# A change to a kernel

A Trainium2 kernel in raw Bass. Each change is traced through the code before it is run; then its result is given, and at the end why.

## The inputs

From the reference program:

~~~python
D_MODEL = 1024
BATCH = 1
SEQ = 1024
DEPTH = 2
DEC_BATCH = 8
DEC_SEQ = 16
PAST_LEN = 128
CHUNK = 64
N_MIXERS = 2
N_A = (DEPTH + 1) // 2
N_B = DEPTH // 2
H_A = 4
DK = D_MODEL // (2 * H_A)
DV = D_MODEL // H_A
QK_W = H_A * DK
V_W = H_A * DV
A_PROJ = 2 * QK_W + 2 * V_W + 2 * H_A
GATE_CAP = 15.0
F_BIAS = 3.0
MLP_CHUNK = 128
G_B = 4
MLP_INNER = 2 * D_MODEL
DG = MLP_INNER // G_B
D_FF = -(-8 * D_MODEL // (3 * 256)) * 256
EPS = 1e-6
kernel_name = 'hybrid_mlstm_chunkmlp_stream_step'
_drawn_inputs = setup_inputs
def setup_inputs(seed: int = 0) -> dict:
    key = jax.random.key(seed)
    ks = jax.random.split(key, 24)
    f32 = jnp.float32
    nrm = lambda k, s, sc: jax.random.normal(k, s, f32) * sc
    a_b_gate = jnp.concatenate([
        nrm(ks[8], (N_A, H_A), 0.1),
        F_BIAS + nrm(ks[9], (N_A, H_A), 0.5)], axis=-1)
    return {
        'x_prompt': nrm(ks[0], (BATCH, SEQ, D_MODEL), 1.0),
        'x_sample': nrm(ks[1], (DEC_BATCH, DEC_SEQ, D_MODEL), 1.0),
        'state_C': nrm(ks[2], (DEC_BATCH, N_A, H_A, DV, DK), 0.1),
        'state_n': nrm(ks[3], (DEC_BATCH, N_A, H_A, DK), 0.5),
        'state_m': nrm(ks[4], (DEC_BATCH, N_A, H_A), 0.5),
        'g_mix': 1.0 + nrm(ks[5], (DEPTH, D_MODEL), 0.02),
        'g_ffn': 1.0 + nrm(ks[6], (DEPTH, D_MODEL), 0.02),
        'g_final': 1.0 + nrm(ks[7], (D_MODEL,), 0.02),
        'a_w_in': nrm(ks[10], (N_A, D_MODEL, A_PROJ), D_MODEL ** -0.5),
        'a_b_gate': a_b_gate,
        'a_g_out': 1.0 + nrm(ks[11], (N_A, V_W), 0.02),
        'a_w_out': nrm(ks[12], (N_A, V_W, D_MODEL), V_W ** -0.5),
        'b_w_in': nrm(ks[13], (N_B, D_MODEL, 2 * MLP_INNER), D_MODEL ** -0.5),
        'b_g_v': 1.0 + nrm(ks[14], (N_B, MLP_INNER), 0.02),
        'b_w_s': nrm(ks[15], (N_B, G_B, MLP_CHUNK, MLP_CHUNK), MLP_CHUNK ** -0.5),
        'b_b_s': 1.0 + nrm(ks[16], (N_B, G_B, MLP_CHUNK), 0.02),
        'b_w_out': nrm(ks[17], (N_B, MLP_INNER, D_MODEL), MLP_INNER ** -0.5),
        'f_w_gu': nrm(ks[18], (DEPTH, D_MODEL, 2 * D_FF), D_MODEL ** -0.5),
        'f_w_down': nrm(ks[19], (DEPTH, D_FF, D_MODEL), D_FF ** -0.5),
    }
def setup_inputs(seed=0):
    import zlib
    import numpy as np
    out = dict(_drawn_inputs(seed))
    spreads = {}
    factors = {'g_ffn': 2.974, 'g_final': 2.865, 'a_g_out': 4.658, 'b_g_v': 2.786, 'b_b_s': 5.418}
    for name, (base, spread) in spreads.items():
        noise = np.random.default_rng([zlib.crc32(name.encode()), seed]).standard_normal(out[name].shape)
        drawn = base * np.exp(spread * noise) if base else spread * noise
        out[name] = __import__('jax').numpy.asarray(drawn.astype(out[name].dtype))
    for name, factor in factors.items():
        out[name] = (out[name] * factor).astype(out[name].dtype)
    return out
~~~

## The kernel

This version passes the check below. Parts that the changes do not touch are left out, as marked.

~~~python
from contextlib import ExitStack
import concourse.bass as bass
import concourse.mybir as mybir
from concourse.alu_op_type import AluOpType as ALU
ACT = mybir.ActivationFunctionType
F32 = mybir.dt.float32
F32R = mybir.dt.float32r
AX_X = mybir.AxisListType.X
P = 128
D = 1024
KD = D // P
SEQ = 1024
DEC_B, DEC_S = 8, 16
NT = (SEQ + DEC_B * DEC_S) // P
NP = SEQ // P
TOK = NT * P
NG = 3
TG = TOK // NG
TPG = NT // NG
H, DK, DV = 4, 128, 256
QK_W, V_W = H * DK, H * DV
A_PROJ = 2 * QK_W + 2 * V_W + 2 * H
CAP = 15.0
INNER = 2 * D
NF = INNER // P
G_B = 4
FPG = NF // G_B
D_FF = 2816
# ... lines 29 to 35 stand in the diff
        self.base = before.end if before else 0
        self.n, self.slots = len(slots), slots
        self.end = self.base + iterations * self.n
        self.back = back
    def count(self, i, u, add=0):
        return i * self.n + (self.base + u + add)
# ... lines 42 to 45 left out
N_FFN = D_FF // (2 * P)
W_GATES = WeightPhase(None, 1, [0], [5])
W_HEADS = WeightPhase(W_GATES, H, [2, 1, 0, 2, 0, 2, 1, 0], [3, 3, 3, 3, 2, 2, 5, 3])
W_FFN0 = WeightPhase(W_HEADS, N_FFN, [2, 1, 0, 2, 1, 0], [3] * 6)
W_BV = WeightPhase(W_FFN0, NF // 4, [2, 1, 0, 1], [3, 2, 3, 2])
W_BU = WeightPhase(W_BV, NF // 4, [2, 1, 0, 1], [3, 2, 3, 2])
W_BO = WeightPhase(W_BU, KD // 2, [2, 0, 2, 0], [2] * 4)
W_FFN1 = WeightPhase(W_BO, N_FFN, [1, 2, 0, 1, 2, 0], [3] * 6)
# ... lines 54 to 64 left out
def build(nc, x_prompt, x_sample, state_C, state_n, state_m, g_mix, g_ffn, g_final,
# ... lines 66 to 69 left out
    with ctx:
        def sb(name, shape, dt=F32, stack=ctx):
            return stack.enter_context(nc.sbuf_tensor(name, shape, dt))
        def sem(name):
            return ctx.enter_context(nc.semaphore(name))
        xT = sb("xT", [P, KD, TOK])
        w_raw = [sb(f"w_raw{r}", [P, KD, P]) for r in range(2)]
        w_hi = [sb(f"w_hi{s}", [P, KD, P], F32R) for s in range(3)]
        w_lo = [sb(f"w_lo{s}", [P, KD, P], F32R) for s in range(3)]
# ... lines 79 to 84 stand in the diff
        with ExitStack() as part:
            xn_hi = sb("xn_hi", [P, KD, TOK], F32R, part)
            xn_lo = sb("xn_lo", [P, KD, TOK], F32R, part)
        with ExitStack() as part:
            x_in = sb("x_in", [P, NT, D], F32, part)
# ... lines 90 to 95 stand in the diff
        with ExitStack() as part:
            def pa(name, shape, dt=F32):
                return sb(name, shape, dt, part)
            sq_a = pa("sq_a", [P, KD, TG])
            ssum_a = pa("ssum_a", [P, TG])
            rstd_a = pa("rstd_a", [P, TG])
# ... lines 102 to 147 left out
        with ExitStack() as part:
            hg_hi = sb("hg_hi", [P, 2, TOK], F32R, part)
            hg_lo = sb("hg_lo", [P, 2, TOK], F32R, part)
# ... lines 151 to 163 stand in the diff
                w_s_in = sb("w_s_in", [P, G_B, P], F32, sub)
            hold_b = sb("hold_b", [P, G_B * P], F32, part)
# ... lines 166 to 178 stand in the diff
        const_ok = sem("const_ok")
        x_loaded = [sem(f"x_loaded{g}") for g in range(NG)]
# ... lines 181 to 183 left out
        raw_loaded = [sem("raw_loaded0"), sem("raw_loaded1")]
# ... lines 185 to 191 stand in the diff
        gt_mm, gt_act, gt_scaled, gt_tr, gate_pe, gate_dve, gate_act = (
# ... lines 193 to 199 left out
        wd_mm, wd_add = sem("wd_mm"), sem("wd_add")
        c_loaded, n_loaded, c_stored = sem("c_loaded"), sem("n_loaded"), sem("c_stored")
# ... lines 202 to 213 stand in the diff
        ln_stat, ln_root, ln_done = sem("ln_stat"), sem("ln_root"), sem("ln_done")
# ... lines 215 to 217 left out
        bu_mm, bu_gelu, bu_gate, bu_bias = sem("bu_mm"), sem("bu_gelu"), sem("bu_gate"), sem("bu_bias")
        ps_hi, ps_lo, ps_in = sem("ps_hi"), sem("ps_lo"), sem("ps_in")
        bo_mm, bo_add = sem("bo_mm"), sem("bo_add")
        yt_pe, yt_act, yt_dve = sem("yt_pe"), sem("yt_act"), sem("yt_dve")
        block = ctx.enter_context(nc.Block())
        def tok(t, g):
            return t[..., g * TG:(g + 1) * TG]
        def tiles(ap):
            return ap.rearrange("p (c t) -> p c t", c=TPG)
        @block.sync
        def _(sp):
            for g in range(NG):
                for c in range(TPG * g, TPG * g + TPG):
                    src = x_prompt[0, c * P:(c + 1) * P, :] if c < NP else x_sample.rearrange("b s d -> (b s) d")
# ... lines 232 to 239 left out
            def load(phase, i, u, src, width=P):
# ... lines 241 to 243 left out
                dst = w_raw[r][:, :, 0:width]
                if len(src.shape) == 2:
                    dst = w_raw[r][:, :, :].rearrange("p k n -> p (k n)")
# ... lines 247 to 261 left out
            with sp.Fori(0, H) as h:
# ... lines 263 to 277 left out
                sp.dma_start(n_prompt[0, 0].rearrange("h (d o) -> h d o", o=1)[bass.ds(h, 1)]
                             .rearrange("a d o -> (a d) o"), c_out[:, 2, 0:1]).then_inc(c_stored, 16)
                sp.wait_ge(t_dve, h * N_DVE + taken(ticket("un")))
                for j in range(2):
                    sp.dma_start(c_to[bass.ds(h, 1), j].rearrange("o v b d -> (o v) b d"), c_nat[:, j, :, :])\
                        .then_inc(c_stored, 16)
                sp.dma_start(n_to[bass.ds(h, 1)].rearrange("o b d -> (o b) d"), n_nat[:, :]).then_inc(c_stored, 16)
            def ffn(layer, phase):
                gu = f_w_gu[layer].rearrange("(k p) n -> p k n", p=P)
                down = f_w_down[layer].rearrange("(k p) n -> k p n", p=P)
                with sp.Fori(0, N_FFN) as i:
                    for c in range(2):
                        load(phase, i, 2 * c, gu[:, :, bass.ds(i * (2 * P) + c * P, P)])
                        load(phase, i, 2 * c + 1, gu[:, :, bass.ds(i * (2 * P) + (D_FF + c * P), P)])
                    for c in range(2):
                        load(phase, i, 4 + c, down[bass.ds(i * 2 + c, 1)].rearrange("o p n -> (o p) n"))
            ffn(0, W_FFN0)
            b_in = b_w_in[0].rearrange("(k p) n -> p k n", p=P)
# ... lines 296 to 302 stand in the diff
                             b_w_s[0, :, 0:DEC_S, 0:DEC_S].rearrange("g t s -> t g s")).then_inc(b_loaded, 16)
            sp.wait_ge(bw_copied, 2)
            def load_gain(q):
                if q >= 2:
                    sp.wait_ge(row_stored[q % 2], 16)
                sp.dma_start(row_buf[q % 2], b_g_v[0:1, q * RQ:(q + 1) * RQ].to_broadcast([P, RQ]))\
                    .then_inc(gv_loaded[q % 2], 16)
            def store_rows(q):
                sp.wait_ge(gv_done, q + 1)
# ... lines 312 to 330 left out
            for c in range(NT):
                sp.wait_ge(yt_act, c + 1)
                sp.wait_ge(yt_dve, c + 1)
                dst = y_prompt[0, c * P:(c + 1) * P, :] if c < NP else y_sample.rearrange("b s d -> (b s) d")
# ... lines 335 to 338 left out
        def _(pool):
            n = 0
            def link(ins):
                nonlocal n
                n += 1
                ins.then_inc(pool_step, 1)
                pool.wait_ge(pool_step, n)
            nc.gpsimd.memset(w_raw[0][:, :, :], 0.0).then_inc(raw_clear, 1)
            link(nc.gpsimd.memset(ident[:, :], 0.0))
            link(nc.gpsimd.affine_select(out=ident[:, :], in_=ident[:, :], compare_op=ALU.not_equal, fill=1.0,
                                         base=0, pattern=[[-1, P]], channel_multiplier=1))
# ... lines 350 to 413 left out
        def _(pe):
            for _ in range(FREE_UNITS - 1):
                pe.drain().then_inc(used, 1)
# ... lines 417 to 426 left out
            def xn(g):
                return (lambda k: tok(xn_hi[:, k, :], g)), (lambda k: tok(xn_lo[:, k, :], g))
# ... lines 429 to 439 stand in the diff
            for c in range(NT):
                if c % TPG == 0:
                    pe.wait_ge(x_loaded[c // TPG], 16 * TPG)
                for half in range(2):
                    t = 2 * c + half
                    if t >= 8:
                        pe.wait_ge(xt_act if half else xt_dve, (t - 8) // 2 + 1)
# ... lines 447 to 451 left out
            pe.wait_ge(xt_dve, 6)
# ... lines 453 to 459 stand in the diff
                ins = unit_piece(W_GATES, 0, g, g)
# ... lines 461 to 489 left out
            with pe.Fori(0, H) as h:
                hi, lo = xn(0)
                for u in range(6):
                    pe.wait_ge(split, W_HEADS.count(h, u, 1))
                    for g in range(NG):
# ... lines 495 to 503 left out
                        if 0 <= n < 9:
                            turn = n
                            if n < 3:
                                pe.wait_ge(a_evac, h * 6 + 3 + n + 1)
                                src = tok(kT[:, :], n)
# ... lines 509 to 603 left out
                pe.wait_ge(split, W_HEADS.count(h, 7, 1))
                for g in range(NG):
                    pe.wait_ge(a_hlo, h * 6 + 2 * g + 2)
                    for j in range(KD):
# ... lines 608 to 610 left out
                        else:
                            pe.wait_ge(wd_add, h * 24 + n - 6 + 1)
                        for a in range(2):
                            ins = passes(bank(n % 6), W_HEADS.slots[6 + a], [j], lambda k: tok(h_hi[:, a, :], g),
# ... lines 615 to 629 stand in the diff
                                pe.wait_ge(gs, i * 6 + g + 1)
                            ins = unit_piece(phase, 2 * c, g, g)
                            ins.then_inc(gm, 1)
                        pe.wait_ge(split, phase.count(i, 2 * c + 1, 1))
                        for g in range(NG):
                            if c == 0:
                                pe.wait_ge(da, i * 24 + 3 + g + 1)
                            else:
# ... lines 638 to 643 stand in the diff
                        for j in range(KD):
                            m = KD * g + j
                            if m < 3:
                                pe.wait_ge(gs, i * 6 + 3 + m + 1)
                            elif m < 6:
                                pe.wait_ge(hf, i * 6 + m + 1)
                            else:
                                pe.wait_ge(da, i * 24 + m + 1)
                            for a in range(2):
                                ins = passes(bank(m % 6), phase.slots[4 + a], [j], lambda k: tok(hg_hi[:, a, :], g),
# ... lines 654 to 686 stand in the diff
            for a, src in enumerate((w_s_in, w_s_smp)):
                for g in range(G_B):
                    ins = pe.transpose(ps[a][:, g * P:(g + 1) * P], src[:, g, :], ident[:, :])
                ins.then_inc(bw_tr, 1)
            pe.wait_ge(mix_ok, 1)
            pe.wait_ge(bv_tok, 12 * (NF // 4))
            for c in range(NT):
                pe.wait_ge(ln_done, c + 1)
                for q in range(4):
# ... lines 696 to 698 left out
                    for k in range(FPG):
                        f = FPG * q + k
                        ins = pe.matmul(ps[t % 8][:, k * P:(k + 1) * P], vs[:, c, f, :], mix[:, c // NP, q, :],
                                        start=True, stop=True)
# ... lines 703 to 708 stand in the diff
                    for g in range(NG):
# ... lines 710 to 712 left out
                        ins.then_inc(bu_mm, 1)
            pe.wait_ge(ps_in, NG * FPG)
            with pe.Fori(0, KD // 2) as i:
                for u in range(4):
                    j, a = u // 2, u % 2
                    pe.wait_ge(split, W_BO.count(i, u, 1))
                    for g in range(NG):
                        if a == 0:
                            pe.wait_ge(bo_add, i * 6 + 3 * j + g + 1)
                        ins = passes(bank(3 * j + g), W_BO.slots[u], range(KD),
                                     lambda k: p_hi[:, TPG * g:TPG * (g + 1), KD * a + k, :],
# ... lines 724 to 757 stand in the diff
                               ps[(2 * c + 1) % 8][:, :].rearrange("p (k t) -> p k t", k=4), ACT.Copy)\
                    .then_inc(xt_act, 1)
# ... lines 760 to 766 stand in the diff
                    act.wait_ge(small_loaded, 32)
                    act.activation(g_bias[:, :], g_bias[:, :], ACT.Copy, scale=1.0 / CAP).then_inc(act_step, 1)
                    act.wait_ge(act_step, 1)
                act.activation(tok(gT[0:2 * H, :], g), bank(g)[0:2 * H, :], ACT.Tanh, bias=g_bias[:, :],
                               scale=1.0 / CAP).then_inc(gt_act, 1)
            act.wait_ge(gt_scaled, 2)
            act.activation(small[:, 1, :, :], small[:, 1, :, :], ACT.Exp, scale=-1.0).then_inc(act_step, 1)
            act.wait_ge(act_step, 2)
            act.activation(small[:, 1, :, :], small[:, 1, :, :], ACT.Ln, bias=ones[:, 0:1]).then_inc(gate_act, 1)
# ... lines 776 to 778 left out
            with act.Fori(0, H) as h:
                for g in range(NG):
                    act.wait_ge(a_mm, h * 18 + g + 1)
                    act.activation(tok(qT[:, :], g), bank(g), ACT.Copy, scale=float(DK) ** -0.5).then_inc(a_evac, 1)
# ... lines 783 to 805 left out
                act.activation(c_smp[:, :, DV], ps[t % 8][:, 0:DEC_B], ACT.Copy).then_inc(t_act, 1)
                t = ticket("cfin")
                act.wait_ge(t_dve, h * N_DVE + taken(ticket("u", NP - 1)))
                act.wait_ge(c_stored, h * 80)
                act.activation(c_out[:, 2, 0:1], state[:, NP, DV:DV + 1], ACT.Copy).then_inc(act_step, 1)
# ... lines 811 to 818 left out
                act.wait_ge(a_fac, h)
# ... lines 820 to 844 stand in the diff
            for c in range(NT):
                for q in range(4):
                    t = 4 * c + q
                    if t % 2:
# ... lines 849 to 851 left out
                        act.activation(vs[:, c, FPG * q:FPG * (q + 1), :],
                                       ps[t % 8][:, :].rearrange("p (f t) -> p f t", f=FPG), ACT.Copy)\
# ... lines 854 to 860 stand in the diff
                g, q = n // FPG, n % FPG
                for f in range(4 * q, 4 * q + 4):
                    ins = act.activation(tiles(tok(p_lo[:, f, :], g)), vs[:, g * TPG:(g + 1) * TPG, f, :], ACT.Copy)
                ins.then_inc(ps_hi, 1)
            p_round(0)
            for n in range(NG * FPG):
# ... lines 867 to 870 left out
                for c in range(TPG * g, TPG * (g + 1)):
# ... lines 872 to 883 stand in the diff
            def link(ins):
                nonlocal n_link
# ... lines 886 to 915 stand in the diff
                                ps[(2 * c) % 8][:, :].rearrange("p (k t) -> p k t", k=4)).then_inc(xt_dve, 1)
# ... lines 917 to 923 stand in the diff
            dve.tensor_scalar(gT[0:2 * H, :], gT[0:2 * H, :], CAP, None, ALU.mult).then_inc(gt_scaled, 1)
            dve.wait_ge(gt_tr, 1)
            link(dve.tensor_copy(gtok[:, :, :].rearrange("p c g -> p (c g)"), ps[3][:, 0:NT * 2 * H]))
# ... lines 927 to 932 left out
            dve.tensor_tensor(lf, lf, tmp, ALU.subtract).then_inc(gate_dve, 1)
            dve.wait_ge(gate_pe, 1)
            link(dve.tensor_copy(bt, ps[4][:, 0:H * NT].rearrange("p (h c) -> p h c", h=H)))
            dve.tensor_tensor(a, ig, bt, ALU.subtract).then_inc(gate_dve, 1)
# ... lines 937 to 978 left out
            with dve.Fori(0, H) as h:
# ... lines 980 to 1070 left out
                ssq, r, t2, std = (nstat[:, k, :] for k in range(4))
# ... lines 1072 to 1084 left out
                for g in range(NG):
                    for j in range(2):
                        t = ticket("ht", 2 * g + j)
                        buf = h_f[:, j * TG:(j + 1) * TG]
                        dve.wait_ge(t_pe, h * NTICK + t + 1)
                        dve.scalar_tensor_tensor(buf, bank(t), g_h[:, j:j + 1], tok(sig_o[:, j, :], g),
                                                 ALU.mult, ALU.mult).then_inc(t_dve, 1)
                        dve.wait_ge(t_dve, h * N_DVE + taken(t))
                        hlink(dve.tensor_copy(tok(h_hi[:, j, :], g), buf))
                        dve.tensor_tensor(tok(h_lo[:, j, :], g), buf, tok(h_hi[:, j, :], g).bitcast(F32),
                                          ALU.subtract).then_inc(a_hlo, 1)
                for n in range(24):
                    g, j = n // KD, n % KD
                    dve.wait_ge(wd_mm, h * 24 + n + 1)
                    dve.tensor_tensor(tok(xT[:, j, :], g), tok(xT[:, j, :], g), bank(n % 6), ALU.add).then_inc(wd_add, 1)
                while step < HS:
# ... lines 1101 to 1117 stand in the diff
                            dve.wait_ge(h_his[layer], i * 6 + m + 1)
                            dve.tensor_tensor(tok(hg_lo[:, c, :], g), buf, tok(hg_hi[:, c, :], g).bitcast(F32),
                                              ALU.subtract).then_inc(h_los[layer], 1)
                    for m in range(24):
                        g, j = m // KD, m % KD
# ... lines 1123 to 1134 stand in the diff
            vrow = vs[:, :, :, :].rearrange("p c f t -> p c (f t)")
            for c in range(NT):
# ... lines 1137 to 1163 left out
            dve.drain().then_inc(bw_copied, 1)
            dve.drain().then_inc(mix_ok, 1)
            for c in range(NT):
# ... lines 1167 to 1172 left out
                for q4 in range(0, 4, 2):
                    t = 4 * c + q4
                    dve.wait_ge(mx_mm, 4 * c + 4)
                    dve.tensor_copy(vs[:, c, FPG * q4:FPG * (q4 + 1), :],
                                    ps[t % 8][:, :].rearrange("p (f t) -> p f t", f=FPG)).then_inc(mx_dve, 1)
            dve.wait_ge(b_mixed, 16)
            dve.wait_ge(mx_act, 2 * NT)
# ... lines 1180 to 1185 stand in the diff
                    piece = vs[:, g * TPG:(g + 1) * TPG, bass.ds(i * 4 + u, 1), :].rearrange("p c o t -> p c (o t)")
                    buf = t_b[:, n % 2, :]
                    gain = gains[:, bass.ds(i * 4 + (G_V + u), 1)]
# ... lines 1189 to 1193 left out
                    else:
                        dve.scalar_tensor_tensor(tiles(buf)[:, 0:2, :], piece[:, 0:2, :], gain,
                                                 pr.to_broadcast([P, 2, P]), ALU.mult, ALU.add)
                        ins = dve.scalar_tensor_tensor(
# ... lines 1198 to 1203 stand in the diff
            for g in range(NG):
                for q4 in range(FPG):
# ... lines 1206 to 1211 left out
            for _ in range(6):
                dve.drain().then_inc(bo_add, 1)
            with dve.Fori(0, KD // 2) as i:
                for n in range(6):
                    j, g = n // 3, n % 3
# ... lines 1217 to 1227 stand in the diff
_OUTS = [(1, SEQ, D), (DEC_B, DEC_S, D), (1, 1, H, DV, DK), (1, 1, H, DK), (1, 1, H),
         (DEC_B, 1, H, DV, DK), (DEC_B, 1, H, DK), (DEC_B, 1, H), (DEC_B, 1, DEC_S, INNER)]
# ... lines 1230 to 1244 left out
~~~

## The check

Each version is built for the chip and then run in the instruction-level simulator with its race detector on. The run must end, and the outputs must be finite and agree with the reference within bounds. A version can fail by a data race, a semaphore race, a deadlock, NaN or inf, wrong values, a read of memory that it has not written, or a refusal by the build. The simulator fills memory that was never written with NaN and refuses most reads of bytes that still belong to an earlier tile. The race detector takes semaphore waits and drains, with what follows from them, as order. Queue order serves between TensorE's matmuls and transposes, except in the row-tile case below; on another engine it does not order a compute instruction's write after an earlier compute instruction's read, whatever the distance. It also counts as data races, when nothing orders them, two engines on one PSUM bank and 32-partition quadrant, reads included; two matmuls from different row tiles of one tiling mode into one bank and quadrant; and two Pool instructions in which different Q7 cores both read or both write the same 16 partitions, the cores being counted from each operand's start partition. A wait on an engine's compute instruction covers its earlier compute instructions. Most reads of SBUF or PSUM bytes last written under another tensor's name are refused, padding included.

## Change 1, to the kernel above

~~~diff
--- before.py
+++ after.py
@@ -29,7 +29,7 @@
 EPS = 1e-6
 BIG = 1e30
 FREE_UNITS = 5
-G_MIX, G_FFN, G_FINAL, G_OUT, G_V, G_ALL = 0, 2 * KD, 4 * KD, 5 * KD, 6 * KD, 6 * KD + NF
+G_OUT, G_MIX, G_FFN, G_FINAL, G_V, G_ALL = 0, KD, 3 * KD, 5 * KD, 6 * KD, 6 * KD + NF
 Q_A, Q_M, Q_WI, Q_EMT, Q_WS, Q_DECAY, NQ = 0, 1, 2, 3, 4, 5, 6
 class WeightPhase:
     def __init__(self, before, iterations, slots, back):
@@ -79,6 +79,7 @@
         ident = sb("ident", [P, P])
         ones = sb("ones", [P, P])
         gains = sb("gains", [P, G_ALL])
+        r_tok = gains[:, 0:NT]
         tri = sb("tri", [P, P])
         tri_s = sb("tri_s", [P, P])
         eps_t = sb("eps_t", [P, 1])
@@ -90,6 +91,7 @@
             gain_rows = sb("gain_rows", [G_ALL, P], F32, part)
         with ExitStack() as part:
             y_out = sb("y_out", [P, NT, D], F32, part)
+            x_gain = sb("x_gain", [P, KD, TOK], F32, part)
         with ExitStack() as part:
             p_lo = sb("p_lo", [P, NF, TOK], F32R, part)
         hold = sb("hold_xn", [P, 2 * KD * TOK])
@@ -151,13 +153,12 @@
             silu = sb("silu", [P, 2, NG, TG], F32, part)
             h_tmp = sb("h_tmp", [P, 2, TG], F32, part)
             sq_f = sb("sq_f", [P, KD, TG], F32, part)
-            ssum_f = sb("ssum_f", [P, TG], F32, part)
-            rstd_f = sb("rstd_f", [P, TG], F32, part)
+            ssum_f = sb("ssum_f", [P, 2, TOK], F32, part)
+            rstd_f = sb("rstd_f", [P, TOK], F32, part)
         with ExitStack() as part:
             vs = sb("vs", [P, NT, NF, P], F32, part)
         with ExitStack() as part:
             p_hi = sb("p_hi", [P, NT, NF, P], F32R, part)
-            mix = sb("mix", [P, 2, G_B, P], F32, part)
             with ExitStack() as sub:
                 bias_b = sb("bias_b", [P, G_B, P], F32, sub)
             with ExitStack() as sub:
@@ -166,13 +167,16 @@
             with ExitStack() as sub:
                 w_s_smp = sb("w_s_smp", [P, G_B, P], F32, sub)
             t_b = sb("t_b", [P, 2, TG], F32, part)
+            with ExitStack() as sub:
+                mix = sb("mix", [P, 2, G_B, P], F32, sub)
+            with ExitStack() as sub:
+                stat = sb("stat", [P, NT, 4, 6], F32, sub)
+                mv = sb("mv", [P, NT, 2], F32, sub)
+                rs_v = sb("rs_v", [P, NT, 2], F32, sub)
+            with ExitStack() as sub:
+                rstd_b = sb("rstd_b", [P, TOK], F32, sub)
         RQ = INNER // 4
         row_buf = [w_s_in[:, :, :].rearrange("p g s -> p (g s)"), t_b[:, :, :].rearrange("p a t -> p (a t)")[:, 0:RQ]]
-        with ExitStack() as part:
-            vs_pad = sb("vs_pad", [P, NT, NF, P], F32, part)
-            stat = sb("stat", [P, NT, 4, 6], F32, part)
-            mv = sb("mv", [P, NT, 2], F32, part)
-            rs_v = sb("rs_v", [P, NT, 2], F32, part)
         ps = [ctx.enter_context(nc.psum_tensor(f"ps{b}", [P, 512], F32)) for b in range(8)]
         def bank(b, n=TG):
             return ps[b % 8][:, 0:n]
@@ -185,7 +189,9 @@
         raw_clear = sem("raw_clear")
         hi_split, split, used = sem("hi_split"), sem("units_split"), sem("units_used")
         squared, summed, mean_sq, rooted = sem("squared"), sem("summed"), sem("mean_sq"), sem("rooted")
-        n_full, n_hi, n_lo = sem("n_full"), sem("n_hi"), sem("n_lo")
+        r_sum, r_root, r_done = sem("r_sum"), sem("r_root"), sem("r_done")
+        r_diag, r_wide, r_ready = sem("r_diag"), sem("r_wide"), sem("r_ready")
+        xn_full, n_full, n_hi, n_lo = sem("xn_full"), sem("n_full"), sem("n_hi"), sem("n_lo")
         dve_step = sem("dve_step")
         act_step = sem("act_step")
         pool_step = sem("pool_step")
@@ -202,12 +208,15 @@
         stored = sem("stored")
         g_mm = [sem(f"g_mm{x}") for x in range(2)]
         u_mm = [sem(f"u_mm{x}") for x in range(2)]
+        g_scaled = [sem(f"g_scaled{x}") for x in range(2)]
+        s_scaled = [sem(f"s_scaled{x}") for x in range(2)]
         g_silu = [sem(f"g_silu{x}") for x in range(2)]
         h_full = [sem(f"h_full{x}") for x in range(2)]
         h_his = [sem(f"h_his{x}") for x in range(2)]
         h_los = [sem(f"h_los{x}") for x in range(2)]
         d_mm = [sem(f"d_mm{x}") for x in range(2)]
         d_add = [sem(f"d_add{x}") for x in range(2)]
+        bv_scaled, bu_scaled = sem("bv_scaled"), sem("bu_scaled")
         bv_mm, bv_gelu, bv_tr, bv_tok = sem("bv_mm"), sem("bv_gelu"), sem("bv_tr"), sem("bv_tok")
         b_loaded, b_mixed = sem("b_loaded"), sem("b_mixed")
         bw_tr, bw_copied, mix_ok = sem("bw_tr"), sem("bw_copied"), sem("mix_ok")
@@ -296,7 +305,7 @@
             with sp.Fori(0, NF // 4) as i:
                 for u in range(4):
                     load(W_BV, i, u, b_in[:, :, bass.ds(i * (4 * P) + (INNER + u * P), P)])
-            sp.wait_ge(bv_tr, 12 * (NF // 4))
+            sp.wait_ge(bv_tr, 2 + 12 * (NF // 4))
             sp.dma_start(w_s_in[:, :, :], b_w_s[0].rearrange("g t s -> t g s")).then_inc(b_loaded, 16)
             for b in range(DEC_B):
                 sp.dma_start(w_s_smp[b * DEC_S:(b + 1) * DEC_S, :, 0:DEC_S],
@@ -429,11 +438,23 @@
             def unit_piece(phase, u, g, b):
                 hi, lo = xn(g)
                 return passes(bank(b), phase.slots[u], range(KD), hi, lo, True, True, g == 0)
-            def norm(n):
-                for g in range(NG):
-                    pe.wait_ge(summed, 3 * n + g + 1)
-                    pe.matmul(bank(6 + g % 2), ones[:, :], (ssum_a if n == 0 else ssum_f)[:, :],
-                              start=True, stop=True).then_inc(mean_sq, 1)
+            def norm0():
+                for g in range(NG):
+                    pe.wait_ge(summed, g + 1)
+                    pe.matmul(bank(6 + g % 2), ones[:, :], ssum_a[:, :], start=True, stop=True).then_inc(mean_sq, 1)
+            def row_sums(n):
+                for c in range(NT):
+                    pe.wait_ge(summed, NG * n + c // TPG + 1)
+                    for half in range(2):
+                        ins = pe.matmul(bank(6, NT)[:, c:c + 1], ssum_f[:, half, c * P:(c + 1) * P], ones[:, 0:1],
+                                        start=half == 0, stop=half == 1)
+                ins.then_inc(r_sum, 1)
+            def widen(k, src):
+                for g in range(NG):
+                    pe.wait_ge(r_diag, NG * k + g + 1)
+                    if g == 2:
+                        pe.wait_ge(r_ready, NG * k + 1)
+                    pe.matmul(bank(7 - g % 2), ones[:, :], src(g), start=True, stop=True).then_inc(r_wide, 1)
             def xn_ready(n, g):
                 pe.wait_ge(n_lo, KD * (NG * n + g + 1))
             pe.wait_ge(const_ok, 1)
@@ -453,7 +474,7 @@
             pe.transpose(ps[2][:, 0:G_ALL], gain_rows[:, :], ident[0:G_ALL, 0:G_ALL]).then_inc(xt_pe, 1)
             pe.wait_ge(xt_dve, NT + 1)
             pe.wait_ge(xt_act, NT)
-            norm(0)
+            norm0()
             pe.wait_ge(split, 1)
             for g in range(NG):
                 xn_ready(0, g)
@@ -615,15 +636,15 @@
                                          lambda k: tok(h_lo[:, a, :], g), a == 0, a == 1,
                                          n == (0, NG * KD - 1)[a])
                         ins.then_inc(wd_mm, 1)
-            def ffn(layer, phase, n):
-                norm(n)
+            def ffn(layer, phase, n, k):
                 gm, um, gs, hf, hl, dm, da = (x[layer] for x in (g_mm, u_mm, g_silu, h_full, h_los, d_mm, d_add))
-                for g in range(NG):
-                    xn_ready(n, g)
-                with pe.Fori(0, N_FFN) as i:
+                def body(i):
+                    first = type(i) is int
                     for c in range(2):
                         pe.wait_ge(split, phase.count(i, 2 * c, 1))
                         for g in range(NG):
+                            if first and c == 0:
+                                xn_ready(n, g)
                             if c == 0:
                                 pe.wait_ge(da, i * 24 + g + 1)
                             else:
@@ -638,6 +659,10 @@
                                 pe.wait_ge(hf, i * 6 + g + 1)
                             ins = unit_piece(phase, 2 * c + 1, g, 3 + g)
                             ins.then_inc(um, 1)
+                            if first and c == 0 and g == 0:
+                                row_sums(n)
+                            if first and c == 0 and g == 1:
+                                widen(k, lambda g: sq_f[:, g, :])
                     pe.wait_ge(split, phase.count(i, 5, 1))
                     for g in range(NG):
                         pe.wait_ge(hl, i * 6 + 3 + g + 1)
@@ -654,33 +679,51 @@
                                              lambda k: tok(hg_lo[:, a, :], g), a == 0, a == 1,
                                              m == (0, NG * KD - 1)[a])
                             ins.then_inc(dm, 1)
-            ffn(0, W_FFN0, 1)
-            norm(2)
-            for g in range(NG):
-                xn_ready(2, g)
-            with pe.Fori(0, NF // 4) as i:
+                body(0)
+                with pe.Fori(1, N_FFN) as i:
+                    body(i)
+            ffn(0, W_FFN0, 1, 0)
+            def v_turn(i, m):
+                pe.wait_ge(bv_gelu, i * 12 + m + 1)
+                if type(i) is not int or m >= 2:
+                    pe.wait_ge(bv_tok, i * 12 + (m - 1))
+                for c in range(TPG):
+                    ins = pe.transpose(bank(6 + m % 2)[:, c * P:(c + 1) * P],
+                                       t_b[:, m % 2, c * P:(c + 1) * P], ident[:, :])
+                ins.then_inc(bv_tr, 1)
+            for _ in range(2):
+                pe.drain().then_inc(bv_tr, 1)
+            for n in range(12):
+                u, g = n // 3, n % 3
+                if g == 0:
+                    pe.wait_ge(split, W_BV.count(0, u, 1))
+                if u == 0:
+                    xn_ready(2, g)
+                if n == 0:
+                    pe.wait_ge(d_add[0], 6 + 24 * N_FFN)
+                if n >= 6:
+                    pe.wait_ge(bv_gelu, n - 6 + 1)
+                unit_piece(W_BV, u, g, n % 6).then_inc(bv_mm, 1)
+                if n == 3:
+                    row_sums(2)
+                if n == 4:
+                    widen(1, lambda g: sq_f[:, g, :])
+                    pe.wait_ge(r_ready, NG * 2)
+                if n >= 5:
+                    for m in range(*((2 * (n - 5), 2 * (n - 5) + 2) if n < 11 else (0, 0))):
+                        if m < n:
+                            v_turn(0, m)
+            v_turn(0, 11)
+            with pe.Fori(1, NF // 4) as i:
                 for u in range(4):
                     pe.wait_ge(split, W_BV.count(i, u, 1))
-                    for g in range(NG + (u == 3)):
+                    for g in range(NG):
                         n = 3 * u + g
-                        if n < 12:
-                            if n < 6:
-                                pe.wait_ge(bv_gelu, i * 12)
-                            else:
-                                pe.wait_ge(bv_gelu, i * 12 + n - 6 + 1)
-                            ins = unit_piece(W_BV, u, g, n % 6)
-                            ins.then_inc(bv_mm, 1)
+                        pe.wait_ge(bv_gelu, i * 12 + (n - 5))
+                        unit_piece(W_BV, u, g, n % 6).then_inc(bv_mm, 1)
                         if n >= 1:
-                            m = n - 1
-                            pe.wait_ge(bv_gelu, i * 12 + m + 1)
-                            if m >= 2:
-                                pe.wait_ge(bv_tok, i * 12 + m - 2 + 1)
-                            else:
-                                pe.wait_ge(bv_tok, i * 12)
-                            for c in range(TPG):
-                                ins = pe.transpose(bank(6 + m % 2)[:, c * P:(c + 1) * P],
-                                                   t_b[:, m % 2, c * P:(c + 1) * P], ident[:, :])
-                            ins.then_inc(bv_tr, 1)
+                            v_turn(i, n - 1)
+                v_turn(i, 11)
             pe.wait_ge(b_loaded, 16 * (1 + DEC_B))
             pe.wait_ge(bv_gelu, 12 * (NF // 4))
             pe.wait_ge(bw_copied, 1)
@@ -703,6 +746,7 @@
                     ins.then_inc(mx_mm, 1)
             pe.wait_ge(mx_act, 2 * NT)
             pe.wait_ge(mx_dve, 2 * NT)
+            widen(2, lambda g: t_b[:, g % 2, :])
             with pe.Fori(0, NF // 4) as i:
                 for u in range(4):
                     pe.wait_ge(split, W_BU.count(i, u, 1))
@@ -724,34 +768,53 @@
                                      lambda k: tok(p_lo[:, KD * a + k, :], g), a == 0, a == 1, g == 0)
                         if a == 1:
                             ins.then_inc(bo_mm, 1)
-            ffn(1, W_FFN1, 3)
-            norm(4)
-            pe.wait_ge(n_full, NG * KD * 5)
+            ffn(1, W_FFN1, 3, 3)
+            pe.wait_ge(d_add[1], 6 + 24 * N_FFN)
             for c in range(NT):
                 for half in range(2):
                     t = 2 * c + half
+                    if t == 6:
+                        row_sums(4)
+                        pe.wait_ge(r_done, 4)
                     if t >= 8:
                         pe.wait_ge(yt_act if half else yt_dve, (t - 8) // 2 + 1)
+                    pe.wait_ge(n_full, KD * (c // TPG + 1))
                     for k in range(4):
                         ins = pe.transpose(ps[t % 8][:, k * P:(k + 1) * P],
-                                           xT[:, 4 * half + k, c * P:(c + 1) * P], ident[:, :])
+                                           x_gain[:, 4 * half + k, c * P:(c + 1) * P], ident[:, :])
                     ins.then_inc(yt_pe, 1)
         @block.scalar
         def _(act):
-            def norm(n):
-                for g in range(NG):
-                    sq = sq_a if n == 0 else sq_f
-                    std = rstd_a if n == 0 else rstd_f
+            def norm0():
+                for g in range(NG):
                     if g:
-                        act.wait_ge(n_lo if n < 4 else n_full, KD * (NG * n + g))
-                    act.activation(sq[:, :, :], tok(xT[:, :, :], g), ACT.Square).then_inc(squared, 1)
-                    act.wait_ge(mean_sq, NG * n + g + 1)
-                    act.activation(std[:, :], bank(6 + g % 2), ACT.Sqrt, bias=eps_t[:, :], scale=1.0 / D)\
+                        act.wait_ge(n_lo, KD * g)
+                    act.activation(sq_a[:, :, :], tok(xT[:, :, :], g), ACT.Square).then_inc(squared, 1)
+                    act.wait_ge(mean_sq, g + 1)
+                    act.activation(rstd_a[:, :], bank(6 + g % 2), ACT.Sqrt, bias=eps_t[:, :], scale=1.0 / D)\
                         .then_inc(rooted, 1)
-                    if n < 4:
-                        for k in range(KD):
-                            act.wait_ge(n_full, KD * (NG * n + g) + k + 1)
-                            act.activation(tok(xn_hi[:, k, :], g), sq[:, k, :], ACT.Copy).then_inc(n_hi, 1)
+                    for k in range(KD):
+                        act.wait_ge(xn_full, KD * g + k + 1)
+                        act.activation(tok(xn_hi[:, k, :], g), sq_a[:, k, :], ACT.Copy).then_inc(n_hi, 1)
+            def norm(n, gain, added, base, late=None):
+                done = 0
+                for g in range(NG):
+                    for k in range(KD):
+                        act.wait_ge(added, base + KD * g + k + 1)
+                        out, says = (xn_hi, n_hi) if n < 4 else (x_gain, n_full)
+                        act.activation(tok(out[:, k, :], g), tok(xT[:, k, :], g), ACT.Copy,
+                                       scale=gains[:, gain + k:gain + k + 1]).then_inc(says, 1)
+                    if late is None or g == NG - 1:
+                        if late is not None:
+                            late()
+                        while done <= g:
+                            if done:
+                                act.wait_ge(summed, NG * n + done)
+                            act.activation(sq_f[:, :, :], tok(xT[:, :, :], done), ACT.Square).then_inc(squared, 1)
+                            done += 1
+                act.wait_ge(r_sum, n if n < 4 else 4)
+                act.activation(r_tok[:, :], bank(6, NT), ACT.Sqrt, bias=eps_t[:, :], scale=1.0 / D)\
+                    .then_inc(r_root, 1)
             for c in range(NT):
                 act.wait_ge(xt_pe, 2 * c + 2)
                 act.activation(xT[:, 4:8, c * P:(c + 1) * P],
@@ -760,7 +823,7 @@
             act.wait_ge(const_ok, 1)
             act.wait_ge(xt_dve, NT + 1)
             act.wait_ge(xt_act, NT)
-            norm(0)
+            norm0()
             for g in range(NG):
                 act.wait_ge(gt_mm, g + 1)
                 if g == 0:
@@ -820,25 +883,19 @@
                 act.wait_ge(a_sqrt, h * 2 + 1)
                 act.activation(nstat[:, 3, :], nstat[:, 2, :], ACT.Sqrt, bias=eps_t[:, :], scale=1.0 / DV)\
                     .then_inc(a_sqrt, 1)
-            def ffn(layer, n):
-                norm(n)
+            def ffn(layer):
                 with act.Fori(0, N_FFN) as i:
                     for c in range(2):
                         for g in range(NG):
-                            act.wait_ge(g_mm[layer], i * 6 + 3 * c + g + 1)
+                            act.wait_ge(g_scaled[layer], i * 6 + 3 * c + g + 1)
                             act.activation(silu[:, c, g, :], bank(g), ACT.Silu).then_inc(g_silu[layer], 1)
-            act.wait_ge(wd_add, 24 * H)
-            act.wait_ge(c_stored, 80 * H)
-            ffn(0, 1)
-            act.wait_ge(d_add[0], 6 + 24 * N_FFN)
-            norm(2)
+            norm(1, G_FFN, wd_add, 24 * (H - 1), lambda: act.wait_ge(c_stored, 80 * H))
+            ffn(0)
+            norm(2, G_MIX + KD, d_add[0], 6 + 24 * (N_FFN - 1))
             with act.Fori(0, NF // 4) as i:
                 for n in range(12):
-                    act.wait_ge(bv_mm, i * 12 + n + 1)
-                    if n >= 2:
-                        act.wait_ge(bv_tr, i * 12 + n - 2 + 1)
-                    else:
-                        act.wait_ge(bv_tr, i * 12)
+                    act.wait_ge(bv_scaled, i * 12 + n + 1)
+                    act.wait_ge(bv_tr, i * 12 + n + 1)
                     act.activation(t_b[:, n % 2, :], bank(n % 6), ACT.Gelu_apprx_tanh).then_inc(bv_gelu, 1)
             act.wait_ge(ln_stat, 1)
             act.activation(rs_v[:, :, 0], mv[:, :, 1], ACT.Sqrt, bias=eps_t[:, :]).then_inc(ln_root, 1)
@@ -854,7 +911,7 @@
                             .then_inc(mx_act, 1)
             with act.Fori(0, NF // 4) as i:
                 for n in range(12):
-                    act.wait_ge(bu_mm, i * 12 + n + 1)
+                    act.wait_ge(bu_scaled, i * 12 + n + 1)
                     act.activation(bank(n % 6), bank(n % 6), ACT.Gelu_apprx_tanh).then_inc(bu_gelu, 1)
             act.wait_ge(bu_gate, 6 + 12 * (NF // 4))
             def p_round(n):
@@ -872,12 +929,13 @@
                     ins = act.activation(p_hi[:, c, 4 * q:4 * q + 4, :], vs[:, c, 4 * q:4 * q + 4, :], ACT.Copy)
                 ins.then_inc(ps_in, 1)
             act.wait_ge(bo_add, 6 + NG * KD)
-            ffn(1, 3)
-            act.wait_ge(d_add[1], 6 + 24 * N_FFN)
-            norm(4)
+            norm(3, G_FFN + KD, bo_add, 6)
+            ffn(1)
+            norm(4, G_FINAL, d_add[1], 6 + 24 * (N_FFN - 1))
+            act.wait_ge(r_done, 4)
             for c in range(NT):
                 act.wait_ge(yt_pe, 2 * c + 2)
-                act.activation(y_out[:, c, D // 2:D], ps[(2 * c + 1) % 8][:, :], ACT.Copy).then_inc(yt_act, 1)
+                act.activation(y_out[:, c, D // 2:D], ps[(2 * c + 1) % 8][:, :], ACT.Copy, scale=r_tok[:, c:c + 1]).then_inc(yt_act, 1)
         @block.vector
         def _(dve):
             n_link = 0
@@ -886,30 +944,58 @@
                 n_link += 1
                 ins.then_inc(dve_step, 1)
                 dve.wait_ge(dve_step, n_link)
-            def norm(n, gain):
-                sq = sq_a if n == 0 else sq_f
-                ss = ssum_a if n == 0 else ssum_f
-                std = rstd_a if n == 0 else rstd_f
-                for g in range(NG):
-                    dve.wait_ge(squared, NG * n + g + 1)
-                    link(dve.tensor_tensor(sq[:, 0:4, :], sq[:, 0:4, :], sq[:, 4:8, :], ALU.add))
-                    link(dve.tensor_tensor(sq[:, 0:2, :], sq[:, 0:2, :], sq[:, 2:4, :], ALU.add))
-                    dve.tensor_tensor(ss[:, :], sq[:, 0, :], sq[:, 1, :], ALU.add).then_inc(summed, 1)
-                    dve.wait_ge(rooted, NG * n + g + 1)
-                    link(dve.reciprocal(std[:, :], std[:, :]))
-                    for k in range(KD):
-                        out = sq[:, k, :] if n < 4 else tok(xT[:, k, :], g)
-                        dve.scalar_tensor_tensor(out, tok(xT[:, k, :], g), gains[:, gain + k:gain + k + 1], std[:, :],
-                                                 ALU.mult, ALU.mult).then_inc(n_full, 1)
-                        if n < 4 and k >= 1:
-                            lo(n, g, k - 1)
-                    if n < 4:
-                        lo(n, g, KD - 1)
-            def lo(n, g, k):
-                sq = sq_a if n == 0 else sq_f
-                dve.wait_ge(n_hi, KD * (NG * n + g) + k + 1)
-                dve.tensor_tensor(tok(xn_lo[:, k, :], g), sq[:, k, :], tok(xn_hi[:, k, :], g).bitcast(F32),
-                                  ALU.subtract).then_inc(n_lo, 1)
+            def norm0():
+                for g in range(NG):
+                    dve.wait_ge(squared, g + 1)
+                    link(dve.tensor_tensor(sq_a[:, 0:4, :], sq_a[:, 0:4, :], sq_a[:, 4:8, :], ALU.add))
+                    link(dve.tensor_tensor(sq_a[:, 0:2, :], sq_a[:, 0:2, :], sq_a[:, 2:4, :], ALU.add))
+                    dve.tensor_tensor(ssum_a[:, :], sq_a[:, 0, :], sq_a[:, 1, :], ALU.add).then_inc(summed, 1)
+                    dve.wait_ge(rooted, g + 1)
+                    link(dve.reciprocal(rstd_a[:, :], rstd_a[:, :]))
+                    for k in range(KD + 1):
+                        if k < KD:
+                            dve.scalar_tensor_tensor(sq_a[:, k, :], tok(xT[:, k, :], g),
+                                                     gains[:, G_MIX + k:G_MIX + k + 1], rstd_a[:, :],
+                                                     ALU.mult, ALU.mult).then_inc(xn_full, 1)
+                        if k >= 1:
+                            dve.wait_ge(n_hi, KD * g + k)
+                            dve.tensor_tensor(tok(xn_lo[:, k - 1, :], g), sq_a[:, k - 1, :],
+                                              tok(xn_hi[:, k - 1, :], g).bitcast(F32), ALU.subtract).then_inc(n_lo, 1)
+            def add_up(n, g):
+                dve.wait_ge(squared, NG * n + g + 1)
+                link(dve.tensor_tensor(sq_f[:, 0:4, :], sq_f[:, 0:4, :], sq_f[:, 4:8, :], ALU.add))
+                dve.tensor_tensor(tok(ssum_f[:, :, :], g), sq_f[:, 0:2, :], sq_f[:, 2:4, :], ALU.add)\
+                    .then_inc(summed, 1)
+            def invert(k):
+                dve.wait_ge(r_root, k)
+                dve.reciprocal(r_tok[:, :], r_tok[:, :]).then_inc(r_done, 1)
+                dve.wait_ge(r_done, k)
+            def widen(k, dst, buf, buffers):
+                for g in range(NG):
+                    if g >= buffers:
+                        dve.wait_ge(r_wide, NG * k + g - buffers + 1)
+                    dve.tensor_tensor(tiles(buf(g)), ident[:, :].unsqueeze(1).to_broadcast([P, TPG, P]),
+                                      r_tok[:, g * TPG:(g + 1) * TPG].unsqueeze(2).to_broadcast([P, TPG, P]),
+                                      ALU.mult).then_inc(r_diag, 1)
+                for g in range(NG):
+                    dve.wait_ge(r_wide, NG * k + g + 1)
+                    dve.tensor_copy(tok(dst[:, :], g), bank(7 - g % 2)).then_inc(r_ready, 1)
+                dve.wait_ge(r_ready, NG * k + NG)
+            def norm(n, gain, k, dst):
+                for g in range(NG):
+                    for j in range(KD):
+                        dve.wait_ge(n_hi, KD * (NG * n + g) + j + 1)
+                        dve.scalar_tensor_tensor(tok(xn_lo[:, j, :], g), tok(xT[:, j, :], g),
+                                                 gains[:, gain + j:gain + j + 1],
+                                                 tok(xn_hi[:, j, :], g).bitcast(F32), ALU.mult, ALU.subtract)\
+                            .then_inc(n_lo, 1)
+                    if n != 1:
+                        add_up(n, g)
+                if n == 1:
+                    for g in range(NG):
+                        add_up(n, g)
+                invert(n)
+                widen(k, dst, lambda g: sq_f[:, g, :], 3)
             for c in range(NT):
                 dve.wait_ge(xt_pe, 2 * c + 1)
                 dve.tensor_copy(xT[:, 0:4, c * P:(c + 1) * P],
@@ -917,7 +1003,7 @@
             dve.wait_ge(xt_pe, 2 * NT + 1)
             dve.tensor_copy(gains[:, :], ps[2][:, 0:G_ALL]).then_inc(xt_dve, 1)
             dve.wait_ge(xt_dve, NT + 1)
-            norm(0, G_MIX)
+            norm0()
             lf, tmp, a, cm = (small[:, k, :, :] for k in range(4))
             bt, mp, mt, mn = (small[:, k, :, :] for k in range(4, 8))
             dve.wait_ge(gt_act, NG)
@@ -1101,17 +1187,25 @@
                     hlink(dve.memset(nstat[:, 2, 0:1], 0.0))
                 assert step == HS, step
             n_link = base + HS * H
-            def ffn(layer, n):
-                norm(n, G_FFN + KD * layer)
+            def ffn(layer, n, k):
                 for _ in range(6):
                     dve.drain().then_inc(d_add[layer], 1)
+                norm(n, G_FFN + KD * layer, k, rstd_f)
                 with dve.Fori(0, N_FFN) as i:
                     for c in range(2):
                         for g in range(NG):
                             m = 3 * c + g
+                            dve.wait_ge(g_mm[layer], i * 6 + m + 1)
+                            dve.tensor_tensor(bank(g), bank(g), tok(rstd_f[:, :], g), ALU.mult)\
+                                .then_inc(g_scaled[layer], 1)
+                        for g in range(NG):
+                            m = 3 * c + g
                             buf = h_tmp[:, m % 2, :]
+                            dve.wait_ge(g_silu[layer], i * 6 + m + 1)
+                            dve.tensor_tensor(silu[:, c, g, :], silu[:, c, g, :], tok(rstd_f[:, :], g), ALU.mult)\
+                                .then_inc(s_scaled[layer], 1)
+                            dve.wait_ge(s_scaled[layer], i * 6 + m + 1)
                             dve.wait_ge(u_mm[layer], i * 6 + m + 1)
-                            dve.wait_ge(g_silu[layer], i * 6 + m + 1)
                             dve.tensor_tensor(buf, silu[:, c, g, :], bank(3 + g), ALU.mult).then_inc(h_full[layer], 1)
                             dve.wait_ge(h_full[layer], i * 6 + m + 1)
                             dve.tensor_copy(tok(hg_hi[:, c, :], g), buf).then_inc(h_his[layer], 1)
@@ -1123,12 +1217,14 @@
                         dve.wait_ge(d_mm[layer], i * 24 + m + 1)
                         dve.tensor_tensor(tok(xT[:, j, :], g), tok(xT[:, j, :], g), bank(m % 6), ALU.add)\
                             .then_inc(d_add[layer], 1)
-            ffn(0, 1)
-            norm(2, G_MIX + KD)
+            ffn(0, 1, 0)
+            norm(2, G_MIX + KD, 1, rstd_b)
             with dve.Fori(0, NF // 4) as i:
                 for n in range(12):
                     u, g = n // 3, n % 3
-                    dve.wait_ge(bv_tr, i * 12 + n + 1)
+                    dve.wait_ge(bv_mm, i * 12 + n + 1)
+                    dve.tensor_tensor(bank(n % 6), bank(n % 6), tok(rstd_b[:, :], g), ALU.mult).then_inc(bv_scaled, 1)
+                    dve.wait_ge(bv_tr, i * 12 + n + 3)
                     dve.tensor_copy(vs[:, g * TPG:(g + 1) * TPG, bass.ds(i * 4 + u, 1), :].rearrange("p c o t -> p c (o t)"),
                                     tiles(bank(6 + n % 2))).then_inc(bv_tok, 1)
             dve.wait_ge(bv_tok, 12 * (NF // 4))
@@ -1180,6 +1276,7 @@
             dve.wait_ge(row_stored[1], 32)
             for _ in range(6):
                 dve.drain().then_inc(bu_gate, 1)
+            widen(2, rstd_b, lambda g: t_b[:, g % 2, :], 2)
             with dve.Fori(0, NF // 4) as i:
                 for n in range(12):
                     u, g = n // 3, n % 3
@@ -1198,6 +1295,8 @@
                             tiles(buf)[:, 2, :].rearrange("p (b s) -> p b s", b=DEC_B),
                             piece[:, 2, :].rearrange("p (b s) -> p b s", b=DEC_B), gain, sm, ALU.mult, ALU.add)
                     ins.then_inc(bu_bias, 1)
+                    dve.wait_ge(bu_mm, i * 12 + n + 1)
+                    dve.tensor_tensor(bank(n % 6), bank(n % 6), tok(rstd_b[:, :], g), ALU.mult).then_inc(bu_scaled, 1)
                     dve.wait_ge(bu_bias, i * 12 + n + 1)
                     dve.wait_ge(bu_gelu, i * 12 + n + 1)
                     dve.tensor_tensor(piece, tiles(buf), tiles(bank(n % 6)), ALU.mult).then_inc(bu_gate, 1)
@@ -1217,11 +1316,13 @@
                     dve.wait_ge(bo_mm, i * 6 + n + 1)
                     out = tok(xT[:, :, :], g)[:, bass.ds(i * 2 + j, 1), :].rearrange("p o t -> p (o t)")
                     dve.tensor_tensor(out, out, bank(n), ALU.add).then_inc(bo_add, 1)
-            ffn(1, 3)
-            norm(4, G_FINAL)
+            ffn(1, 3, 3)
+            for g in range(NG):
+                add_up(4, g)
+            invert(4)
             for c in range(NT):
                 dve.wait_ge(yt_pe, 2 * c + 1)
-                dve.tensor_copy(y_out[:, c, 0:D // 2], ps[(2 * c) % 8][:, :]).then_inc(yt_dve, 1)
+                dve.tensor_scalar(y_out[:, c, 0:D // 2], ps[(2 * c) % 8][:, :], r_tok[:, c:c + 1], None, ALU.mult).then_inc(yt_dve, 1)
 _INS = ['x_prompt', 'x_sample', 'state_C', 'state_n', 'state_m', 'g_mix', 'g_ffn', 'g_final',
         'a_w_in', 'a_b_gate', 'a_g_out', 'a_w_out', 'b_w_in', 'b_g_v', 'b_w_s', 'b_b_s', 'b_w_out',
         'f_w_gu', 'f_w_down']
~~~

### Trace

1. Hunks in the diff's order.
 - Gain columns are renumbered: G_OUT 0, G_MIX 8, G_FFN 24, G_FINAL 40, G_V 48. `r_tok = gains[:, 0:NT]` is a nine-column alias.
 - `x_gain` joins `y_out`. `ssum_f` becomes [P,2,TOK] and `rstd_f` becomes [P,TOK].
 - `mix`, `stat`/`mv`/`rs_v` and the new `rstd_b` overlay one another behind `t_b`. `vs_pad` goes.
 - New semaphores: r_sum, r_root, r_done, r_diag, r_wide, r_ready, xn_full, g_scaled, s_scaled, bv_scaled, bu_scaled.
 - SP waits for `bv_tr` at 2 + 48.
 - TensorE: norm0, row_sums (bank 6), widen (banks 7, 6, 7), a peeled first FFN trip, a peeled BV trip with `v_turn`, and a new final transpose.
 - ScalarE: `norm` writes xn_hi or x_gain scaled by the gain, then squares, then takes the root into r_tok.
 - VectorE: lo parts, add_up, invert, widen, and scaling of PSUM banks in place before Silu and Gelu.

2. Gains. Does `r_tok` (columns 0 to 8) destroy a gain still needed? Columns 0 to 7 are G_OUT and column 8 is the first G_MIX gain of layer 0. The first `r_tok` write follows `r_sum`, which follows `summed` 6, which VectorE posts after all heads. norm0 was the user of column 8. Norm 1 starts at column 24, norm 2 at 16, norm 4 at 40. No overlap bites.

3. Space. Printed persistent tensors: xT 36864, w_raw 8192, w_hi 12288, w_lo 12288, ident, ones, tri and tri_s 2048, gains 256, eps_t 4, hold 73728, in all 145668. The p_hi part is 73728 + 2048 + 3072 + 4608 = 83456. The sum is 229124, against 229376 for 224 KiB. The old version summed to 228612, already above 208 KiB, so the smaller figure is not the limit in force. The FFN part is 9216·3 + 3072 + 12288 + 9216 + 4608 = 56832, below vs. The head part is left out. Nothing printed overflows, with 252 bytes before padding.

4. Norm 1. ScalarE waits `wd_add` at 72 + 8g + k + 1 and posts n_hi 25 to 48. VectorE waits `KD * (NG * n + g) + j + 1`, that is 25 to 48, and posts n_lo 25 to 48. TensorE needs n_lo 32, 40, 48. Overwriting xn_hi during head 3 is covered, since wd_mm follows head 3's projections in order. Squares: g=2 runs all three, with `summed` 4 and 5 between them, and VectorE posts 4 to 6 afterwards. No cycle.

5. row_sums and widen, k=0. Each column's start and accumulate are adjacent, so a later start's clearing of bank 6 bits harms no open group. ScalarE reads bank 6 before r_root 1; r_done and r_diag follow before widen touches it at g=1. At g=2, bank 7 is reused after r_ready 1. The diag buffers sq_f[0..2] are written after invert has waited r_done, which covers the last adds. For ffn(0), TensorE does its gate pieces, up piece 0, row_sums, up piece 1, widen. VectorE needs nothing from g_mm until widen ends. The order progresses.

6. FFN loop. First trip: VectorE scales banks 0 to 2 (g_scaled 1 to 3), ScalarE posts Silu, VectorE multiplies silu by rstd (s_scaled waited), then by bank 3+g. TensorE's c=1 gate piece waits `gs`, which follows the scale. The trips from 1 to 10 use i*6 and i*24 as before. At the end d_add is 6 + 264 = 270.

7. BV, peeled trip on TensorE: which values of m does `v_turn(0, m)` get? Two drains set bv_tr to 2. The lines are `for m in range(*((2 * (n - 5), 2 * (n - 5) + 2) if n < 11 else (0, 0)))` and `if m < n`.
 - n=5: m=0,1, both below 5.
 - n=6: 2,3. n=7: 4,5. n=8: 6,7. All pass.
 - n=9: 8 passes, and 9 < 9 is false.
 - n=10: 10 < 10 is false, and 11 < 10 is false.
 - n=11: empty range.
 After the loop comes `v_turn(0, 11)`. The turns made are 0 to 8 and 11; turns 9 and 10 are never issued.

8. Do the other engines need the missing turns? Run the first trips. After row_sums(2) at n=3 and widen(1) at n=4, r_ready reaches 6 and VectorE enters its loop. VectorE n=0: bv_mm 1, bv_scaled 1, then waits `bv_tr, i * 12 + n + 3` = 3. ScalarE has bv_tr 1 from the drains and posts bv_gelu 1. TensorE at n=5 makes turn 0, so bv_tr is 3, VectorE copies and bv_tok is 1. Turns 1 to 8 follow in the same manner; turn 8 at n=9 waits bv_gelu 9 and bv_tok 7 and lifts bv_tr to 2 + 9 = 11.
 VectorE n=8 waits 11 and passes. VectorE n=9 waits bv_mm 10, posts bv_scaled 10, then waits bv_tr 12. ScalarE n=9 has bv_scaled 10 and bv_tr at least 10, so bv_gelu is 10; at n=10 it waits bv_scaled 11.

9. Can TensorE lift bv_tr to 12? Pieces n=10 and n=11 need bv_gelu 5 and 6, both met. Then `v_turn(0, 11)` executes `pe.wait_ge(bv_gelu, i * 12 + m + 1)` = 12. bv_gelu stands at 10. ScalarE needs bv_scaled 11 from VectorE, VectorE needs bv_tr 12 from TensorE, and TensorE needs bv_gelu 12 from ScalarE. Does another engine post bv_tr? The printed posts are the two drains and v_turn, both on TensorE; SP only waits on it, at 50. The cycle is closed on every schedule.

10. Remaining places. The later BV trips make turns 0 to 10 in the loop and 11 after it, twelve in all; only the peeled trip lacks two. widen(2) uses t_b after row_stored[1] 32, and rstd_b over mix after the mixing matmuls were evacuated. BU: bank n%6 goes bu_mm, bu_scaled, bu_gelu, bu_gate in turn. The tail: row_sums(4) takes bank 6 before transpose t=6, which waits r_done 4; x_gain (xn_lo's bytes) is written after the last gate and up matmuls. None of these shows a fault, and all but the shared norms lie behind the stall.

11. Weighing. Nothing earlier than the BV phase shows a race or an unwritten read on the printed lines; the build's space is tight but fits by the printed sum. The missing turns 9 and 10 give a three-engine circular wait regardless of timing. The forecast is a deadlock in the first trip of the BV phase, with VectorE at bv_tr 12, ScalarE at bv_scaled 11 and TensorE at bv_gelu 12.

Verdict before the run: it deadlocks (chance of passing: 3 in 100).

### Result

The version deadlocked.

~~~text
DeadlockException: Deadlock detected!
simulate(): machine quiescent with 5 timeline(s) still parked — deadlock:
  Core 0: PE waits for ACT, ACT waits for DVE, DVE waits for PE.
  The program has branches, so an instruction said to be still to come may never run.
  Core 0: PE is stuck at I-3591 (EventSemaphore, just before kernel.py:691): bv_gelu (Sem188) is 10 and must be >= 12. ACT I-6522 (Activation, kernel.py:899) adds 1 on each pass of its loop, and ACT is stuck in that loop at I-6571; 11 more instructions would add to it.
  Core 0: ACT is stuck at I-6571 (EventSemaphore, just before kernel.py:899): bv_scaled (Sem185) is 10 and must be >= 11. DVE I-7998 (TensorTensor, kernel.py:1226) adds 1 on each pass of its loop, and DVE is stuck in that loop at I-9116; 11 more instructions would add to it.
  Core 0: DVE is stuck at I-9116 (FusedRegOps, just before kernel.py:1228): bv_tr (Sem189) is 11 and must be >= 12. PE I-3594 (Matmult, kernel.py:691) would add 1, but comes 3 instructions after I-3591, where PE is stuck; 12 more instructions would add to it.
  Core 0: SP is stuck at I-9021 (FusedRegOps, just before kernel.py:256): units_split (Sem113) is 104 and must be >= 105. PL I-741 (TensorTensor, kernel.py:401) adds 1 on each pass of its loop, and PL is stuck in that loop at I-9052; 17 more instructions would add to it.
  Core 0: PL is stuck at I-9052 (FusedRegOps, just before kernel.py:397): units_used (Sem114) is 107 and must be >= 108. PE I-3610 (Matmult, kernel.py:430) would add 1, but comes 8 instructions after I-3591, where PE is stuck; 23 more instructions would add to it.
~~~

## Trying a fix

Steps 7 to 9 found this: the peeled trip omits turns 9 and 10. PE at `bv_gelu` 10 of 12 is `v_turn(0, 11)`; ACT at `bv_scaled` 10 of 11 and DVE at `bv_tr` 11 of 12 close the ring. SP and PL queue behind PE's unissued pieces.

~~~diff
--- before.py
+++ after.py
@@ -711,7 +711,6 @@
                     pe.wait_ge(r_ready, NG * 2)
                 if n >= 5:
-                    for m in range(*((2 * (n - 5), 2 * (n - 5) + 2) if n < 11 else (0, 0))):
-                        if m < n:
-                            v_turn(0, m)
+                    for m in range(min(2 * (n - 5), n - 1), min(2 * (n - 5) + 2, n)):
+                        v_turn(0, m)
             v_turn(0, 11)
             with pe.Fori(1, NF // 4) as i:
~~~

The ranges now give turns 0 to 7 in pairs at n=5 to 8, then 8, 9 and 10 at n=9 to 11, before turn 11. Each turn's piece is already issued, and `bv_tr` ends the trip at 14, as the next trip needs. No space changes. The main risk is a fault the stall hid, above all the overlay of `mix` with `mv` and `rs_v`, whose use lies in left-out lines. A pass is likelier than not. Chance of passing: 74 in 100.

The patched version passed the check.

The pass confirms the cause, and no second fault behind the stall showed, the overlay of `mix` with `mv` and `rs_v` included; the forecast named that risk without seeing the left-out lines. The patch cures the fault: it issues the two missing turns and adds no wait beyond their own. It gives up no part of the change. The patched version was not run on a chip.

## Why change 1 failed

The rule comes from the code: a wait needs its increments, and those of turns 9 and 10 were never issued before it. Before the change every trip ran one loop with `range(NG + (u == 3))` and `m = n - 1`, which made each of the twelve turns once. A chip would hang too (not run): the cycle is in the program's own waits, and the Trainium skill's page "Debugging Trainium Hangs" lists an unsatisfiable set of semaphore waits as a cause.

The trace in hindsight. The forecast was right, and by the real cause. Step 7 decided it by listing the turns, and steps 8 and 9 followed the counters to the waits that the message reports. Step 3 rested partly on left-out lines, since the head part was not summed; the fact that this version was built and run settles that space sufficed. The simulator got through the first norm, the heads and the first FFN to the BV phase, which agrees with steps 4 to 6. For what lies behind the stall, step 10's view is supported by the patched version, which passed with only this loop changed.

To carry over. When the first trip of a software-pipelined loop is peeled with a catch-up schedule, list every index the bounds and guard let through up to the last trip, and check that each appears once. Then compare the increments issued with the next wait on each engine.
